# A change to a kernel

A Trainium2 kernel in Tile. Each change is traced through the code before it is run; then its result is given, and at the end why.

## The inputs

From the reference program:

~~~python
D_MODEL = 1024
BATCH = 1
SEQ = 1024
DEPTH = 1
D_RNN = 1024
RNN_BLOCKS = 8
RNN_BLOCK_W = D_RNN // RNN_BLOCKS
CONV_W = 4
LRU_C = 8.0
N_HEADS = 8
QK_NOPE = 128
QK_ROPE = 64
QK_DIM = QK_NOPE + QK_ROPE
V_DIM = 128
Q_LORA = 256
KV_LORA = 256
ROPE_THETA = 10000.0
Q_BLOCK = 128
N_GROUPS = 8
EXPERTS_PER_GROUP = 8
N_EXPERTS = N_GROUPS * EXPERTS_PER_GROUP
TOP_K = 2
D_EXPERT = 256
MOE_BLOCK = 128
EPS = 1e-6
IN_SPLITS = (D_RNN, D_RNN, Q_LORA, KV_LORA, QK_ROPE, D_MODEL, D_MODEL)
D_IN = D_RNN + D_RNN + Q_LORA + KV_LORA + QK_ROPE + D_MODEL + D_MODEL
kernel_name = "hybrid_rglru_mla_hiermoe_block"
~~~

The reference program's inputs, by name, type and shape:

~~~text
x: float32 [1, 1024, 1024]
positions: int32 [1, 1024]
norm1_g: float32 [1, 1024]
w_in: float32 [1, 1024, 4672]
conv_w: float32 [1, 4, 1024]
conv_b: float32 [1, 1024]
lru_wa: float32 [1, 8, 128, 128]
lru_ba: float32 [1, 1024]
lru_wx: float32 [1, 8, 128, 128]
lru_bx: float32 [1, 1024]
lru_lambda: float32 [1, 1024]
w_rnn_o: float32 [1, 1024, 1024]
q_norm_g: float32 [1, 256]
w_uq: float32 [1, 256, 1536]
kv_norm_g: float32 [1, 256]
w_ukv: float32 [1, 256, 2048]
qk_norm_q_g: float32 [1, 192]
qk_norm_k_g: float32 [1, 192]
w_mla_o: float32 [1, 1024, 1024]
w_out: float32 [1, 1024, 1024]
norm2_g: float32 [1, 1024]
router_wg: float32 [1, 1024, 8]
router_bg: float32 [1, 8]
router_we: float32 [1, 1024, 64]
router_be: float32 [1, 64]
exp_w1: float32 [1, 64, 1024, 256]
exp_w3: float32 [1, 64, 1024, 256]
exp_w2: float32 [1, 64, 256, 1024]
~~~

## The kernel

This version passes the check below. Parts that the changes do not touch are left out, as marked.

~~~python
import contextlib
import math
from contextlib import ExitStack
import numpy as np
import concourse.bass as bass
import concourse.tile as tile
from concourse import mybir
from concourse._compat import with_exitstack
F32 = mybir.dt.float32
F32R = mybir.dt.float32r
BF16 = mybir.dt.bfloat16
I32 = mybir.dt.int32
U32 = mybir.dt.uint32
AF = mybir.ActivationFunctionType
ALU = mybir.AluOpType
AX = mybir.AxisListType
PSUM = bass.MemoryType.PSUM
DRAM = bass.MemoryType.DRAM
S = 1024
D = 1024
NB = S // 128
KD = D // 128
H = 8
DN = 128
DR = 64
DQ = DN + DR
DV = 128
LQ = 256
EPS = 1e-6
CQ0 = 2048
NC3 = 576
NG = 8
# ... lines 33 to 39 stand in the diff
RB = 2
JI = 6
def f32v(ap):
    return ap.bitcast(F32)
@with_exitstack
def block_kernel(ctx, tc, x, positions, norm1_g, w_in, conv_w, conv_b, lru_wa, lru_ba, lru_wx,
                 lru_bx, lru_lambda, w_rnn_o, q_norm_g, w_uq, kv_norm_g, w_ukv, qk_norm_q_g,
                 qk_norm_k_g, w_mla_o, w_out, norm2_g, router_wg, router_bg, router_we, router_be,
                 exp_w1, exp_w3, exp_w2, out):
    nc = tc.nc
    x = x[0]
    out = out[0]
    positions = positions[0]
    (norm1_g, w_in, conv_w, conv_b, lru_wa, lru_ba, lru_wx, lru_bx, lru_lambda, w_rnn_o, q_norm_g,
     w_uq, kv_norm_g, w_ukv, qk_norm_q_g, qk_norm_k_g, w_mla_o, w_out, norm2_g, router_wg,
     router_bg, router_we, router_be, exp_w1, exp_w3, exp_w2) = [
        a[0] for a in (norm1_g, w_in, conv_w, conv_b, lru_wa, lru_ba, lru_wx, lru_bx, lru_lambda,
                       w_rnn_o, q_norm_g, w_uq, kv_norm_g, w_ukv, qk_norm_q_g, qk_norm_k_g,
                       w_mla_o, w_out, norm2_g, router_wg, router_bg, router_we, router_be,
                       exp_w1, exp_w3, exp_w2)]
    def pool_of(**kw):
        if kw.get("space") is not DRAM:
# ... lines 62 to 76 left out
    nc.gpsimd.affine_select(out=ident, in_=ident, compare_op=ALU.not_equal, fill=1.0, base=0,
                            pattern=[[-1, 128]], channel_multiplier=1)
    def rsqrt(out_ap, in_ap, n, cnt):
# ... lines 80 to 82 left out
        yi = tiny.tile([128, n], I32, name="rs_i")
        eng.tensor_single_scalar(yi, vh.bitcast(I32), 1, op=ALU.logical_shift_right)
# ... lines 85 to 100 left out
    def mm3(ps, lh, ll, rh, rl, start, stop):
        nc.tensor.matmul(ps, lh, rh, start=start, stop=False)
        nc.tensor.matmul(ps, lh, rl, start=False, stop=False)
        nc.tensor.matmul(ps, ll, rh, start=False, stop=stop)
# ... lines 105 to 112 left out
    def halt():
        while opened:
            opened.pop().release()
# ... lines 116 to 133 left out
    posi = early.tile([8, 128], I32, name="posi")
    g1b = early.tile([128, D], F32, name="g1b")
# ... lines 136 to 143 left out
    HR = DR // 2
# ... lines 145 to 153 left out
        for tb in range(NB):
# ... lines 155 to 183 left out
    def softplus_consts():
# ... lines 185 to 196 left out
        acc = early.tile([128, 8], F32, name="sp_a")
        nc.vector.memset(acc, 1.0 / 19)
        for n in range(8, -1, -1):
            nc.vector.tensor_tensor(acc, acc, t2, op=ALU.mult)
            nc.vector.tensor_scalar(acc, acc, 1.0 / (2 * n + 1), None, op0=ALU.add)
        nc.vector.tensor_tensor(acc, acc, t, op=ALU.mult)
        mx = early.tile([128, 8], F32, name="sp_m")
        nc.vector.tensor_scalar(mx, lamc, -1.0, 0.0, op0=ALU.mult, op1=ALU.max)
        nc.vector.scalar_tensor_tensor(sp8, acc, 2.0, mx, op0=ALU.mult, op1=ALU.add)
# ... lines 206 to 216 left out
    def prod(ps, w, ah, al):
        wh, wl = w
        for k in range(KD):
            for hf in range(2):
                s_ = slice(hf * 512, hf * 512 + 512)
                nc.tensor.matmul(ps[:, s_], wh[:, k], ah[:, k, s_], start=k == 0, stop=False)
            for hf in range(2):
                s_ = slice(hf * 512, hf * 512 + 512)
                nc.tensor.matmul(ps[:, s_], wh[:, k], al[:, k, s_], start=False, stop=False)
            for hf in range(2):
                s_ = slice(hf * 512, hf * 512 + 512)
                nc.tensor.matmul(ps[:, s_], wl[:, k], ah[:, k, s_], start=False, stop=k == KD - 1)
    with pool_of(name="p1", bufs=2) as p1, pool_of(name="p1w", bufs=1) as p1w, \
# ... lines 230 to 234 left out
        def load_x(tb):
            xts[tb] = p1.tile([128, D], F32, name="xt", bufs=XB)
            nc.sync.dma_start(xts[tb], x[tb * 128:(tb + 1) * 128, :])
        def stage_t(tb):
            xt = xts.pop(tb)
            ss = tiny.tile([128, 1], F32, name="ss")
            u = p1.tile([128, D], F32, name="u", bufs=UB)
            nc.scalar.activation(u, xt, AF.Square, accum_out=ss)
            rs = tiny.tile([128, 1], F32, name="rs")
            rsqrt(rs, ss, 1, D)
# ... lines 245 to 276 left out
        def stage_c(tb):
            cn = cns.pop(tb)
# ... lines 279 to 288 left out
        nc.scalar.dma_start(g1b, bcast(norm1_g, D))
# ... lines 290 to 303 left out
        for tb in range(NB):
# ... lines 305 to 320 left out
        ps = p1c.tile([128, 2, 512], F32, name="pc").rearrange("p a b -> p (a b)")
        prod(ps, load_w(w_in_r[:, :, 0:128]), uTh, uTl)
        nc.scalar.activation(xp0[:, 4:], ps, AF.Copy)
# ... lines 324 to 326 left out
        pt = p1t.tile([128, 512], F32, name="tp")
# ... lines 328 to 331 left out
    def product(w_src, ah, al, pps=pps):
        w = load_w(w_src)
        ps = pps.tile([128, S], F32, name="pp")
        prod(ps, w, ah, al)
        return ps
    with pool_of(name="lw", bufs=2) as lw, pool_of(name="lr", bufs=1) as lr:
# ... lines 338 to 340 left out
        def lru_front(i):
            if i:
                px = product(w_in_r[:, :, i * 128:(i + 1) * 128], uTh, uTl)
            py = product(w_in_r[:, :, 1024 + i * 128:1024 + (i + 1) * 128], uTh, uTl)
# ... lines 345 to 348 left out
            nc.scalar.activation(gl, py, AF.Gelu_apprx_tanh)
# ... lines 350 to 360 left out
            for src, shape, nm in ((wg, [128, 2, 128], "wg"), (xc, [128, S], "xc")):
                hi = lw.tile(shape, F32R, name=nm + "h")
                lo = lw.tile(shape, F32R, name=nm + "l")
# ... lines 364 to 367 left out
        def lru_back(i, st):
            gl, (wgh, wgl, xch, xcl), xc = st
            ba, bx = [pch[:, 40 + 8 * j + i:41 + 8 * j + i] for j in range(2)]
            pg = []
            for a in range(2):
                p_ = pps.tile([128, S], F32, name="pp")
                for n, (w_, x_) in enumerate(((wgh, xch), (wgh, xcl), (wgl, xch))):
                    for hf in range(2):
                        s_ = slice(hf * 512, hf * 512 + 512)
                        nc.tensor.matmul(p_[:, s_], w_[:, a], x_[:, s_], start=n == 0,
# ... lines 378 to 406 left out
    def load_act(pool, pools, src, nm):
        ah = pool.tile([128, KD, S], F32R, name=nm + "h")
        al = pool.tile([128, KD, S], F32R, name=nm + "l")
        for k in range(KD):
            raw = pools.tile([128, S], F32, name="gt")
# ... lines 412 to 422 left out
        c0 = 3648 + n * 128 if n < KD else 2624 + (n - KD) * 128
# ... lines 424 to 435 left out
    def tokens_weights(hp, pool, nm_):
        wq = []
        for nm, src, n in (("q", w_uq_r[:, :, hp * 384:hp * 384 + 384], 384),
                           ("kv", w_ukv_r[:, :, hp * 512:hp * 512 + 512], 512)):
            raw = pool.tile([128, 2, n], F32, name=nm_)
            nc.sync.dma_start(raw, src)
            wh = qw.tile([128, 2, n], F32R, name="wh" + nm)
            wl = qw.tile([128, 2, n], F32R, name="wl" + nm)
# ... lines 444 to 446 left out
        pairs[hp] = {"wq": wq}
# ... lines 448 to 472 left out
    slots, raws = [], {}
# ... lines 474 to 489 left out
    with pool_of(name="hd", bufs=2) as hd, \
# ... lines 491 to 498 left out
        nc.gpsimd.affine_select(out=mask[:, S - 128:S], in_=mask[:, S - 128:S],
                                compare_op=ALU.is_ge, fill=-1.0e30, base=0,
                                pattern=[[-1, 128]], channel_multiplier=1)
        def tokens_start(hp):
            pr = pairs[hp]
            vp = vpo if hp % 2 else vpe
# ... lines 505 to 532 left out
        def tokens_end(pr, hf):
            ssq = pr["ssq"][:, hf * 4:hf * 4 + 4]
            nc.vector.tensor_tensor(ssq[:, :, 2:4], ssq[:, :, 2:4],
                                    sspe[:, hf * 4:hf * 4 + 4, None].to_broadcast([128, 4, 2]),
# ... lines 537 to 542 left out
        gpq = gpe[:, 0][:, None, :].to_broadcast([128, 4, DR])
        def head_chain(pr, j, hf, eng=nc.gpsimd):
# ... lines 545 to 548 left out
            eng.tensor_tensor(ks[:, :, j], ks[:, :, j], rk.to_broadcast([128, 4, DN]),
                                    op=ALU.mult)
            kp = tm.tile([128, 4, 2, DR], F32, name="kp", bufs=2)
            for d in range(2):
                eng.tensor_tensor(kp[:, :, d], kro_, rk.to_broadcast([128, 4, DR]),
                                        op=ALU.mult)
            qp = tm.tile([128, 4, 2, DR], F32, name="qp", bufs=2)
            xg = tm.tile([128, 4, DR], F32, name="xg")
            eng.tensor_tensor(xg, qs[:, :, j, DN:DQ], gpq, op=ALU.mult)
            x1, x2_ = xg[:, :, 0:HR], xg[:, :, HR:DR]
            for a, b, sl_, op in ((x1, x2_, slice(0, HR), ALU.subtract),
                                  (x2_, x1, slice(HR, DR), ALU.add)):
# ... lines 561 to 567 left out
        def head_T(pr, j, hf, which):
            if ("t", j) not in pr:
                pr["t", j] = {nm: hd.tile([128, S], F32R, name=nm)
                              for nm in ("qnh", "qnl", "knh", "knl", "qpe", "kph", "kpl")}
# ... lines 572 to 575 left out
            s_ = slice(hf * 512, hf * 512 + 512)
# ... lines 577 to 583 left out
            if which < 2:
                a, b = (("qnh", "qnl"), ("knh", "knl"))[which]
                gcol = pch[:, 64 + which:65 + which]
                nc.scalar.activation(t[a][:, s_], pt, AF.Copy, scale=gcol)
                nc.vector.scalar_tensor_tensor(t[b][:, s_], pt, gcol, f32v(t[a][:, s_]),
                                               op0=ALU.mult, op1=ALU.subtract)
            elif which == 2:
                hi_of(t["qpe"][:, s_], pt)
                lo_of(t["qpe"][64:128, s_], pt[64:128], t["qpe"][64:128, s_], nc.vector)
            else:
                hi_of(t["kph"][:, s_], pt)
                lo_of(t["kpl"][0:64, s_], pt[0:64], t["kph"][0:64, s_], nc.vector)
        Ps = {}
        quads = {}
        def attn_a(h, qb):
# ... lines 599 to 602 left out
            ps = sps.tile([128, S], F32, name="s")
            w = e if e <= 512 else e // 2
            nw = e // w
            psv = ps.rearrange("p (a b) -> p a b", b=512)[:, 0:nw, 0:w]
# ... lines 607 to 624 left out
        def attn_b(h, qb):
            P = Ps.pop((h, qb))
            o0 = (qb % 2) * 128
            for w in range(qb // 4 + 1):
# ... lines 629 to 637 left out
                hi_of(ph_[:, 0:n, o0:o0 + 128], pt[:, 0:n])
                lo_of(pl_[:, 0:n, o0:o0 + 128], pt[:, 0:n], ph_[:, 0:n, o0:o0 + 128], nc.vector)
        def attn_c(h, g):
# ... lines 641 to 644 left out
            for kb in range(last + 1):
                o0 = 128 if kb == last else 0
                ph_, pl_ = quads[h, g, kb // 4]
                mm3(po[:, o0:256], vh[:, kb], vl[:, kb], ph_[:, kb % 4, o0:256],
                    pl_[:, kb % 4, o0:256], kb == 0, kb == last)
# ... lines 650 to 662 left out
        def bg_work(h):
            hp, j = divmod(h, 2)
# ... lines 665 to 679 left out
            if j == 0:
                if hp + 1 < H // 2:
                    tokens_weights(hp + 1, pp, "P")
                transposes(pairs[hp], 1, 0)
                transposes(pairs[hp], 1, 1)
                if hp + 1 < H // 2:
                    pr = pairs[hp + 1]
                    add(0.0, tokens_start, hp + 1)
# ... lines 688 to 691 left out
            elif hp + 1 < H // 2:
                pr = pairs[hp + 1]
# ... lines 694 to 730 left out
        for n in range(len(seq) + LA):
# ... lines 732 to 746 left out
            if n < len(seq):
                while bg and done / total <= mdone:
# ... lines 749 to 751 left out
                    bg.pop(0)
                    f(*a)
                    done += c
    xs_d = dram.tile([S, D], F32, name="xs_d")
    NT_ = NE // 2
    tab_d = dram.tile([128 * NT_, 4], F32, name="tab_d")
    slots, wp0 = slots
    xgp = open_pool(name="xgp", bufs=1)
# ... lines 760 to 765 left out
    def load_wo(pool, k):
        t = pool.tile([128, 2, D], F32R, name=f"wo{k}")
# ... lines 768 to 771 left out
    for h in range(OE, H):
        hi = xgp.tile([128, S], F32R, name=f"x{2 * (h - OE)}")
        lo = xgp.tile([128, S], F32R, name=f"x{2 * (h - OE) + 1}")
# ... lines 775 to 782 left out
    for i in range(KD):
        if i + 2 < KD:
            load_w2(wp0 if (i + 2) % 3 == 0 else wpool, i + 2, raw_())
        w = w2s.pop(i)
# ... lines 787 to 791 left out
        for k in range(KD):
            for a, b in ((0, 0), (0, 1), (1, 0)):
                for hf in range(2):
                    s_ = slice(hf * 512, hf * 512 + 512)
                    nc.tensor.matmul(pb[:, s_], w[:, a, k], oT[k][b][:, s_],
# ... lines 797 to 805 left out
    close_pool(wpool)
    close_pool(wp0)
    rt = open_pool(name="rt", bufs=1, side="right")
    iota512 = const.tile([128, 512], F32, name="cs")
    nc.gpsimd.iota(iota512, pattern=[[1, 512]], base=0, channel_multiplier=0,
                   allow_small_or_imprecise_dtypes=True)
    eid_all = rt.tile([128, NB, 2], F32, name="eid_all")
    gate_all = rt.tile([128, NB, 2], F32, name="gate_all")
    ov_all = rt.tile([128, NB, 2], F32, name="ov_all")
    rst_all = rt.tile([128, NB], F32, name="rst_all")
    jint = rt.tile([128, 1], I32, name="jint")
    jpos = rt.tile([128, NB * 2], F32, name="jpos")
    jrecs = rt.tile([128, NB * 2, 4], F32, name="jrecs")
    tokid = rt.tile([128, NB], F32, name="tokid")
    nc.gpsimd.iota(tokid, pattern=[[128, NB]], base=0, channel_multiplier=1,
                   allow_small_or_imprecise_dtypes=True)
    tri = rt.tile([128, 128], BF16, name="tri")
    nc.gpsimd.memset(tri, 1.0)
    nc.gpsimd.affine_select(out=tri, in_=tri, compare_op=ALU.is_gt, fill=0.0, base=0,
# ... lines 825 to 838 stand in the diff
    nc.gpsimd.memset(tin[:, :, 0:1], BIG)
    nc.gpsimd.memset(tin[:, :, 3:4], BIG)
    nc.gpsimd.tensor_scalar(tokb, tokid, BIG, None, op0=ALU.add)
    nc.sync.dma_start(tab_d.rearrange("(p a) c -> p (a c)", p=128),
                      tin.rearrange("p a c -> p (a c)"))
    g2col = const.tile([128, KD], F32, name="g2col")
    nc.gpsimd.dma_start(g2col, norm2_g.rearrange("(p k) -> p k", k=KD))
# ... lines 846 to 856 stand in the diff
            pool_of(name="r", bufs=2, side="right") as rp, \
            pool_of(name="xps", bufs=2, space=PSUM) as xps, \
            pool_of(name="t2ps", bufs=2, space=PSUM) as t2ps, \
            pool_of(name="rps", bufs=1, space=PSUM) as rps:
        wr = wo.tile([128, KD, 72], F32, name="wr")
        nc.gpsimd.dma_start(wr[:, :, 0:8], router_wg.rearrange("(k p) c -> p k c", p=128))
        nc.gpsimd.dma_start(wr[:, :, 8:72], router_we.rearrange("(k p) c -> p k c", p=128))
        rb = wo.tile([128, 72], F32, name="rb")
        nc.gpsimd.dma_start(rb[:, 0:8], bcast(router_bg, 8))
        nc.gpsimd.dma_start(rb[:, 8:72], bcast(router_be, 64))
# ... lines 867 to 875 stand in the diff
                nc.sync.dma_start(xt, x[tb * 128:tb * 128 + 128, :])
                ms = (xo if tb % 2 else xe).tile([128, 2, KD, 128], F32R, name="ms")
                for kh in range(2):
                    ksl = slice(kh * 4, kh * 4 + 4)
                    src = mg[tb // 2][:, ksl, tb % 2 * 128:tb % 2 * 128 + 128]
                    early_ = tb == 0 and kh == 0
                    with tc.high_priority(offset=tc.tile_snap_priority() - marks["b"] + 1) \
                            if early_ else contextlib.nullcontext():
                        hi_of(ms[:, 0, ksl], src)
                        lo_of(ms[:, 1, ksl], src, ms[:, 0, ksl], nc.vector)
                blk[tb] = xt, ms, xps.tile([128, D], F32, name="px")
            xt, ms, px = blk[tb]
            for k in range(*((0, 2), (2, KD))[half]):
                for a, b in ((0, 0), (0, 1), (1, 0)):
                    for hf in range(2):
                        s_ = slice(hf * 512, hf * 512 + 512)
                        nc.tensor.matmul(px[:, s_], ms[:, a, k], wos[k][:, b, s_],
                                         start=k == 0 and a + b == 0, stop=k == KD - 1 and a == 1)
        def route(tb):
            xt, ms, px = blk.pop(tb)
# ... lines 896 to 903 stand in the diff
            warm(30, tri)
            ss = tiny.tile([128, 2], F32, name="ss")
            for hf in range(2):
                s_ = slice(hf * 512, hf * 512 + 512)
                nc.vector.tensor_tensor(xt[:, s_], xt[:, s_], px[:, s_], op=ALU.add)
                junk = wo.tile([128, 512], BF16, name="junk", bufs=2)
                nc.scalar.activation(junk, xt[:, s_], AF.Square, accum_out=ss[:, hf:hf + 1])
            nc.scalar.dma_start(xs_d[tsl, :], xt)
            nc.scalar.dma_start(out[tsl, :], xt)
            nc.vector.tensor_tensor(ss[:, 0:1], ss[:, 0:1], ss[:, 1:2], op=ALU.add)
            rec = rp.tile([128, 2, 4], F32, name="rec", bufs=4)
            nc.vector.memset(rec, 0.0)
            rst = rst_all[:, tb:tb + 1]
            rsqrt(rst, ss[:, 0:1], 1, D)
            nc.vector.tensor_copy(rec[:, :, 2], rst.to_broadcast([128, 2]))
            nc.vector.tensor_copy(rec[:, :, 0], tokid[:, tb:tb + 1].to_broadcast([128, 2]))
            uT2 = xgp.tile([128, KD, 128], F32, name=f"x{3 + tb % 2}")
            for hf in range(2):
                pt = t2ps.tile([128, 4, 128], F32, name="tp")
# ... lines 923 to 929 left out
            if tb:
                first_tile(*blk["late"])
            if tb == 0:
                nc.gpsimd.tensor_tensor(wr, wr, g2c[:, :, None].to_broadcast([128, KD, 72]),
# ... lines 934 to 937 left out
            lg = rp.tile([128, 72], F32, name="lg")
            nc.vector.scalar_tensor_tensor(lg, pl, rst, rb, op0=ALU.mult, op1=ALU.add)
            gm8 = rp.tile([128, 8], F32, name="gm8")
            gi8 = rp.tile([128, 8], U32, name="gi8")
            nc.vector.max(gm8, lg[:, 0:8])
            nc.vector.max_index(gi8, gm8, lg[:, 0:8])
            gif = rp.tile([128, 1], F32, name="gif")
            nc.vector.tensor_copy(gif, gi8[:, 0:1])
            if tb < NB - 1:
                yield
            last = tb == NB - 1
            pk = pks[:, 0:64]
            ohg = rp.tile([128, 8], F32, name="ohg")
            nc.vector.tensor_scalar(ohg, iota512[:, 0:8], gif, None, op0=ALU.is_equal)
            em = rp.tile([128, 8, 8], F32, name="em")
            nc.vector.tensor_tensor(em, lg[:, 8:72].rearrange("p (g e) -> p g e", g=8),
                                    ohg[:, :, None].to_broadcast([128, 8, 8]), op=ALU.mult)
            ein = rp.tile([128, 8], F32, name="ein")
            nc.vector.reduce_sum(ein, em.rearrange("p g e -> p e g"), axis=AX.X)
            e8 = rp.tile([128, 8], F32, name="e8")
            ei8 = rp.tile([128, 8], U32, name="ei8")
            nc.vector.max(e8, ein)
            nc.vector.max_index(ei8, e8, ein)
            eif = rp.tile([128, 2], F32, name="eif")
            nc.vector.tensor_copy(eif, ei8[:, 0:2])
            eid = eid_all[:, tb]
            nc.vector.scalar_tensor_tensor(eid, gif.to_broadcast([128, 2]), 8.0, eif, op0=ALU.mult,
                                           op1=ALU.add)
            gB = rp.tile([128, 2], F32, name="gB")
# ... lines 967 to 969 left out
            nc.vector.scalar_tensor_tensor(gB, gB, -BIG, tokb[:, tb:tb + 1].to_broadcast([128, 2]),
                                           op0=ALU.mult, op1=ALU.add)
            oh = rp.tile([128, 2, 64], F32, name="oh")
            nc.vector.tensor_tensor(oh, iota512[:, 0:64][:, None, :].to_broadcast([128, 2, 64]),
                                    eid[:, :, None].to_broadcast([128, 2, 64]), op=ALU.is_equal)
            oh64 = rp.tile([128, 64], BF16, name="oh64")
            nc.vector.tensor_tensor(oh64, oh[:, 0], oh[:, 1], op=ALU.add)
            if tb:
                nc.tensor.matmul(pk, ones, acc, start=True, stop=False)
            nc.tensor.matmul(pk, tri, oh64, start=tb == 0, stop=True)
            warm(25, oh64)
            ngm = rp.tile([128, 1], F32, name="ngm")
            nc.vector.tensor_scalar(ngm, gm8[:, 0:1], -1.0, None, op0=ALU.mult)
            ge = rp.tile([128, 8], F32, name="ge")
            gs = rp.tile([128, 1], F32, name="gs")
            nc.scalar.activation(ge, lg[:, 0:8], AF.Exp, bias=ngm, accum_out=gs)
            nem = rp.tile([128, 1], F32, name="nem")
            nc.vector.tensor_scalar(nem, e8[:, 0:1], -1.0, None, op0=ALU.mult)
            ee = rp.tile([128, 2], F32, name="ee")
            nc.scalar.activation(ee, e8[:, 0:2], AF.Exp, bias=nem)
            hi4 = rp.tile([128, 1], F32, name="hi4")
            nc.vector.tensor_scalar(hi4, gif, 4.0, float(64 * NT_ - 4), op0=ALU.is_ge, op1=ALU.mult)
            nc.vector.tensor_tensor(hi4, hi4, gif, op=ALU.add)
            ps_ = rp.tile([128, 2], F32, name="ps_")
            nc.vector.tensor_scalar(ps_, eif, 4.0, hi4, op0=ALU.mult, op1=ALU.add)
            m1 = rp.tile([128, 2, 64], F32, name="m1")
            nc.vector.tensor_tensor(m1, oh, pk[:, None, :].to_broadcast([128, 2, 64]),
                                    op=ALU.mult)
            re = rp.tile([128, 2], F32, name="re")
            nc.vector.reduce_sum(re, m1, axis=AX.X)
            ovf = ov_all[:, tb]
# ... lines 1001 to 1009 stand in the diff
            for j in range(2):
                nc.vector.tensor_tensor(rec[:, j, 3:4], gB[:, j:j + 1], oB[:, 1 - j:2 - j],
                                        op=ALU.min)
            rec0 = rp.tile([128, 2, 4], F32, name="rec0")
            for c in (0, 3):
                nc.vector.tensor_scalar(rec0[:, :, c], rec[:, :, c], -BIG, None, op0=ALU.add)
            den = rp.tile([128, 1], F32, name="den")
            nc.vector.scalar_tensor_tensor(den, ee[:, 0:1], ee[:, 1:2], gs, op0=ALU.add,
                                           op1=ALU.mult)
            nc.vector.reciprocal(den, den)
# ... lines 1020 to 1035 stand in the diff
                sc = nc.gpsimd.indirect_dma_start(
                    out=tab_d, out_offset=bass.IndirectOffsetOnAxis(ap=pos, axis=0),
                    in_=rec[:, j], in_offset=None, bounds_check=128 * NT_ - 1, oob_is_err=False)
# ... lines 1039 to 1044 stand in the diff
                rest = route(tb - 1)
                next(rest)
            product(tb, 1)
            if tb:
                for _ in rest:
                    pass
        for _ in route(NB - 1):
            pass
    close_pool(wop)
    w1_r = exp_w1.rearrange("e (p k) f -> e p k f", k=KD)
    w3_r = exp_w3.rearrange("e (p k) f -> e p k f", k=KD)
    w2_r = exp_w2.rearrange("e (p k) c -> e p k c", k=2)
# ... lines 1057 to 1072 stand in the diff
    st = {}
    nw = [0]
# ... lines 1075 to 1083 stand in the diff
        if c < OE:
            return slots.tile([128, 2048], F32, name=f"c{c}")
        if c < OE + 4:
# ... lines 1087 to 1107 stand in the diff
                for o in others:
                    tc.declare_no_dep(ins.ins, o.ins, reason="their rows differ")
        moved.setdefault(t, []).append(ins)
# ... lines 1111 to 1119 stand in the diff
            pt = ps.tile([128, 4, 128], F32, name=pname)
            for kk in range(4):
                nc.tensor.transpose(pt[:, kk, 0:n], x_r[:, hf * 4 + kk], ident[0:n, 0:n])
            nc.vector.tensor_tensor(
                xT[:, hf * 4:hf * 4 + 4, 0:n], pt[:, :, 0:n],
                g2col[:, hf * 4:hf * 4 + 4, None].to_broadcast([128, 4, n]), op=ALU.mult)
    def select(t):
        xT = rows_("T").rearrange("p (k t) -> p k t", k=KD)
        features(st["xg", t], 128, xT, cps, "c")
        st["xT", t] = xT
    def load(t, srcs):
        for src in srcs:
            for j in range(2):
                c = wchunk()
                nc.sync.dma_start(c, src[expert_of(t, j)].rearrange("p k f -> p (k f)"))
                st.setdefault(("w", t), []).append(c)
    def load_halves(t):
        cs = [wchunk() for j in range(4)]
        st["w", t] += cs
        for hf in range(2):
# ... lines 1140 to 1143 left out
        for s_ in (slice(0, 512), slice(512, 1024)):
            for j, c in enumerate(cs[2:]):
                nc.sync.dma_start(c.rearrange("p (k c) -> p k c", k=2)[:, :, s_],
                                  w2_r[expert_of(t, j), :, :, s_])
    def gated(ph, rst, hs):
        nc.scalar.activation(hs, ph[:, 0:256], AF.Silu, scale=rst)
        nc.vector.scalar_tensor_tensor(hs, ph[:, 256:512], rst, hs, op0=ALU.mult, op1=ALU.mult)
    def gemm1(t):
        xT = st.pop(("xT", t))
        w = st["w", t]
        ph = hps.tile([128, 512], F32, name="ph")
        for wi in range(2):
            for k in range(KD):
                for j in range(2):
                    nc.tensor.matmul(
                        ph[64 * j:64 * j + 64, wi * 256:wi * 256 + 256],
# ... lines 1160 to 1162 left out
        hs = eh.tile([128, 256], F32, name="hs")
        gated(ph, rec_of(t, 2), hs)
        st["hs", t] = hs
    def turn(t):
        hs = st.pop(("hs", t))
        pt = tps2.tile([128, 2, 128], F32, name="pt")
        for kk in range(2):
            nc.tensor.transpose(pt[:, kk], hs.rearrange("t (p k) -> t k p", k=2)[:, kk], ident)
        hT = eh.tile([128, 2, 128], F32, name="hT")
        nc.scalar.activation(hT, pt, AF.Copy)
        st["hT", t] = hT
    def gemm2(t):
        hT = st.pop(("hT", t))
        w2 = st["w", t][4:]
        xo = st["xg", t]
        for hf in range(2):
            py = yps.tile([128, 512], F32, name="py")
            for kk in range(2):
                for j in range(2):
                    o_ = kk * D + hf * 512
                    nc.tensor.matmul(py[64 * j:64 * j + 64], hT[:, kk, 64 * j:64 * j + 64],
                                     w2[j][:, o_:o_ + 512], start=kk == 0, stop=kk == 1)
# ... lines 1185 to 1192 stand in the diff
        ohv = const.tile([128, P2, 64], BF16, name="kro")
        nc.vector.tensor_tensor(ohv, i64, eidf[:, :, None].to_broadcast([128, P2, 64]),
# ... lines 1195 to 1202 stand in the diff
        pt = cps.tile([128, 512], F32, name="c")
        for tb in range(NB):
            for b in range(tb):
                nc.tensor.matmul(pk[:, tb], ones, ohb[:, b], start=b == 0, stop=False)
            nc.tensor.matmul(pk[:, tb], tri, ohb[:, tb], start=tb == 0, stop=True)
        for b in range(NB):
            nc.tensor.matmul(pt[:, 0:64], ones, ohb[:, b], start=b == 0, stop=b == NB - 1)
        m = rows_("T").rearrange("p (a e) -> p a e", e=64)
        m4 = m.rearrange("p (a b) e -> p a b e", b=2)
        for j in range(2):
            nc.vector.tensor_tensor(m4[:, :, j], oh4[:, :, j], pk, op=ALU.mult)
        ro = jt[:, 0:P2]
        nc.vector.reduce_sum(ro, m, axis=AX.X)
        nji = jt[:, 192:256].bitcast(I32)
        nc.vector.tensor_scalar(nji, pt[:, 0:64], 63.0, None, op0=ALU.add)
        nc.vector.tensor_single_scalar(nji, nji, 6, op=ALU.logical_shift_right)
        njf = jt[:, 256:320]
        nc.vector.tensor_copy(njf, nji)
        inc = jt[:, 320:384]
        nc.vector.tensor_tensor_scan(inc, onef, njf, 0.0, op0=ALU.mult, op1=ALU.add)
        nc.vector.tensor_scalar(jint, inc[:, 63:64], -1.0, 0.0, op0=ALU.add, op1=ALU.max)
        nc.vector.tensor_tensor(inc, inc, njf, op=ALU.subtract)
        nc.vector.tensor_tensor(m, ohv, inc[:, None, :].to_broadcast([128, P2, 64]), op=ALU.mult)
        bs = jt[:, 384:384 + P2]
        nc.vector.reduce_sum(bs, m, axis=AX.X)
        nc.vector.scalar_tensor_tensor(ro, bs, 64.0, ro, op0=ALU.mult, op1=ALU.add)
        nc.vector.scalar_tensor_tensor(ro, ovfl, BIG, ro, op0=ALU.mult, op1=ALU.add)
        nc.vector.tensor_scalar(jpos, ro, -BIG, None, op0=ALU.add)
        nc.vector.memset(jrecs, 0.0)
        r4 = jrecs.rearrange("p (a b) c -> p a b c", b=2)
        for j in range(2):
            nc.vector.tensor_scalar(r4[:, :, j, 0], tokid, -BIG, None, op0=ALU.add)
            nc.vector.tensor_copy(r4[:, :, j, 3], rst_all)
        nc.vector.tensor_copy(jrecs[:, :, 1], gate_all.rearrange("p a b -> p (a b)"))
        nc.vector.tensor_copy(jrecs[:, :, 2], eidf)
    def job_rec(jp, ps, op, onm):
        pt = ps.tile([128, 512], F32, name="c")
        for c in range(4):
            oh = op.tile([128, 4, 64], F32, name=onm)
            c4 = slice(c * 4, c * 4 + 4)
            nc.vector.tensor_tensor(oh, iota512[:, 0:64][:, None, :].to_broadcast([128, 4, 64]),
                                    jpos[:, c4][:, :, None].to_broadcast([128, 4, 64]),
                                    op=ALU.is_equal)
            for q in range(4):
                nc.tensor.matmul(pt[0:64, 0:4], oh[:, q], jrecs[:, c * 4 + q],
                                 start=c + q == 0, stop=c + q == 6)
        rec = jp.tile([64, 4], F32, name="jrec")
        nc.vector.tensor_copy(rec, pt[0:64, 0:4])
        nc.vector.tensor_scalar(rec[:, 0:1], rec[:, 0:1], BIG, None, op0=ALU.add)
        ji = jp.tile([64, 2], I32, name="ji")
        nc.vector.tensor_copy(ji[:, 0:1], rec[:, 0:1])
        nc.vector.tensor_copy(ji[:, 1:2], rec[:, 2:3])
# ... lines 1255 to 1266 stand in the diff
            t = wtile()
# ... lines 1268 to 1277 stand in the diff
        ph = ps[1].tile([128, 512], F32, name=pname[1])
        for wi in range(2):
            for k in range(KD):
# ... lines 1281 to 1298 stand in the diff
                o_ = kk * D + hf * 512
# ... lines 1300 to 1311 stand in the diff
    for t in range(NT_):
        if t == 1:
# ... lines 1314 to 1320 stand in the diff
        gather_out(t)
        if t == JI:
            next(job)
        if 3 <= t + 2 < NT_ - 1:
            load(t + 2, (w1_r, w3_r, w2_r))
        elif t + 2 == NT_ - 1:
            load(t + 2, (w1_r,))
            load_halves(t + 2)
        if t in (JI + 2, JI + 3):
            next(job)
# ... lines 1331 to 1340 stand in the diff
    gemm2(NT_ - 1)
    scatter(NT_ - 1)
    for p_ in (cps, yps, tps2, hps, eh, eg, ew):
# ... lines 1344 to 1351 stand in the diff
            rec, ji = job_rec(jb, jps, jb, "joh")
            wn = iter(range(8))
            def wt():
                return jb.tile([128, 2048], F32, name=f"jw{next(wn)}")
            for _ in job_run(rec, ji, jb, wt, (jps, jps, jps, jpy), ("c", "ph", "pt", "py"),
                             jbt.get):
                pass
    halt()
_INS = ["x", "positions", "norm1_g", "w_in", "conv_w", "conv_b", "lru_wa", "lru_ba", "lru_wx",
        "lru_bx", "lru_lambda", "w_rnn_o", "q_norm_g", "w_uq", "kv_norm_g", "w_ukv",
        "qk_norm_q_g", "qk_norm_k_g", "w_mla_o", "w_out", "norm2_g", "router_wg", "router_bg",
        "router_we", "router_be", "exp_w1", "exp_w3", "exp_w2"]
def kernel(**inputs):
    import concourse.bacc as bacc
    from concourse.bass_utils import run_bass_kernel_spmd
    nc = bacc.Bacc("TRN2", target_bir_lowering=False, num_devices=1)
    arrays, args = {}, []
    for name in _INS:
        a = np.ascontiguousarray(inputs[name])
        arrays[f"in_{name}_dram"] = a
        args.append(nc.dram_tensor(f"in_{name}_dram", a.shape, mybir.dt.from_np(a.dtype),
                                   kind="ExternalInput").ap())
    args.append(nc.dram_tensor("out_0_dram", (1, S, D), F32, kind="ExternalOutput").ap())
# ... lines 1375 to 1378 left out
~~~

## The check

Each version is built for the chip and then run in the instruction-level simulator with its race detector on. The run must end, and the outputs must be finite and agree with the reference within bounds. A version can fail by a data race, a semaphore race, a deadlock, NaN or inf, wrong values, a read of memory that it has not written, or a refusal by the build. The simulator fills memory that was never written with NaN and refuses most reads of bytes that still belong to an earlier tile. Tile gives a tile its slot at its first write; tiles of one tag take their slots in the order in which the code first writes them, while other ready work may be reordered; a deadlock over slots is found when the kernel is built.

## Change 1, to the kernel above

~~~diff
--- before.py
+++ after.py
@@ -33,7 +33,7 @@
 NE = 64
 DE = 256
 BIG = 1048576.0
-NW = 19
+NW = 20
 PMS = [6]*10
 JQ = 7
 WB = (1, 2)
@@ -825,14 +825,13 @@
                             pattern=[[1, 128]], channel_multiplier=-1)
     ones = rt.tile([128, 128], BF16, name="ones")
     nc.gpsimd.memset(ones, 1.0)
-    rec_0 = rt.tile([128, 4], F32, name="rec_0")
-    tok_0 = rt.tile([128, 2], I32, name="tok_0")
+    rec_0 = rt.tile([128, 2, 4], F32, name="rec_0")
+    tok_0 = rt.tile([128, 2, 2], I32, name="tok_0")
     nc.gpsimd.memset(rec_0, 0.0)
-    nc.gpsimd.memset(rec_0[:, 0:1], BIG)
-    nc.gpsimd.memset(rec_0[:, 3:4], BIG)
+    nc.gpsimd.memset(rec_0[:, :, 0:4:3], BIG)
     tokb = rt.tile([128, NB], F32, name="tokb")
-    iota0 = rt.tile([128, 128], F32, name="iota0")
-    nc.gpsimd.iota(iota0, pattern=[[NT_, 128]], base=0, channel_multiplier=0,
+    iota0 = rt.tile([128, 256], F32, name="iota0")
+    nc.gpsimd.iota(iota0, pattern=[[1, 2], [NT_, 128]], base=0, channel_multiplier=0,
                    allow_small_or_imprecise_dtypes=True)
     tin = rt.tile([128, NT_, 4], F32, name="tin")
     nc.gpsimd.memset(tin, 0.0)
@@ -846,11 +845,24 @@
     g2c = const.tile([128, KD], F32, name="g2c")
     nc.gpsimd.dma_start(g2c, norm2_g.rearrange("(k p) -> p k", p=128))
     blk = {}
+    ring = {}
+    pools = {}
     def rows_in(xg, at, src=xs_d):
-        return nc.gpsimd.indirect_dma_start(
+        return tc.keep_in_program_order(nc.gpsimd.indirect_dma_start(
             out=xg, out_offset=None, in_=src,
             in_offset=bass.IndirectOffsetOnAxis(ap=at, axis=0),
-            bounds_check=S - 1, oob_is_err=False)
+            bounds_check=S - 1, oob_is_err=False))
+    def rows_(kind):
+        i = ring[kind] = ring.get(kind, -1) + 1
+        if kind == "T":
+            return xgp.tile([128, D], F32, name=f"x{3 + i % 2}")
+        nm = ("x2", "x0", "o0", "o1", "x1")[i % 5]
+        xg = (xgp if nm[0] == "x" else pools["eg"]).tile([128, D], F32, name=nm)
+        if i < 5:
+            m = nc.gpsimd.memset(xg, 0.0)
+            if i > 1:
+                tc.keep_in_program_order(m)
+        return xg
     with pool_of(name="xe", bufs=1, side="right") as xe, \
             pool_of(name="xo", bufs=1, side="right") as xo, \
             pool_of(name="wo", bufs=1, side="right") as wo, \
@@ -867,9 +879,13 @@
         pks = rps.tile([128, 512], F32, name="pk")
         acc = wo.tile([128, 64], BF16, name="acc")
         def first_tile(oh0, rec):
-            for j in range(2):
-                nc.tensor.matmul(pks[:, 128:132], oh0[:, j], rec[:, j], start=j == 0, stop=j == 1)
-            nc.vector.tensor_tensor(rec_0, rec_0, pks[:, 128:132], op=ALU.add)
+            for t in range(2):
+                for j in range(2):
+                    nc.tensor.matmul(pks[:, 128 + 4 * t:132 + 4 * t],
+                                     oh0[:, j, t * 128:t * 128 + 128], rec[:, j], start=j == 0,
+                                     stop=j == 1)
+            r_ = rec_0.rearrange("p t c -> p (t c)")
+            nc.vector.tensor_tensor(r_, r_, pks[:, 128:136], op=ALU.add)
         def product(tb, half):
             if half == 0:
                 xt = xgp.tile([128, D], F32, name=f"x{tb % 3}")
@@ -896,8 +912,7 @@
             tsl = slice(tb * 128, tb * 128 + 128)
             if tb == NB - 1:
                 blk["warm"] = xps.tile([128, D], F32, name="px")
-                blk["xg"] = xgp.tile([128, D], F32, name="x2")
-                nc.gpsimd.memset(blk["xg"], 0.0)
+                blk["xg"] = [rows_("x") for t in range(2)]
             def warm(n, lhsT):
                 for _ in range(n if tb == NB - 1 else 0):
                     nc.tensor.matmul(blk["warm"][0:lhsT.shape[1], 0:128], lhsT, ones, start=True, stop=True)
@@ -1001,9 +1016,9 @@
             nc.vector.tensor_scalar(ovf, re, 64.0, None, op0=ALU.is_ge)
             nc.vector.scalar_tensor_tensor(ps_, re, float(NT_), ps_, op0=ALU.mult, op1=ALU.add)
             nc.vector.scalar_tensor_tensor(ps_, ovf, BIG, ps_, op0=ALU.mult, op1=ALU.add)
-            oh0 = rp.tile([128, 2, 128], F32, name="oh0")
-            nc.vector.tensor_tensor(oh0, iota0[:, None, :].to_broadcast([128, 2, 128]),
-                                    ps_[:, :, None].to_broadcast([128, 2, 128]), op=ALU.is_equal)
+            oh0 = rp.tile([128, 2, 256], F32, name="oh0")
+            nc.vector.tensor_tensor(oh0, iota0[:, None, :].to_broadcast([128, 2, 256]),
+                                    ps_[:, :, None].to_broadcast([128, 2, 256]), op=ALU.is_equal)
             oB = rp.tile([128, 2], F32, name="oB")
             nc.vector.scalar_tensor_tensor(oB, ovf, -BIG, tokb[:, tb:tb + 1].to_broadcast([128, 2]),
                                            op0=ALU.mult, op1=ALU.add)
@@ -1020,16 +1035,6 @@
             nc.vector.tensor_scalar(gate_all[:, tb], ee, den, None, op0=ALU.mult)
             nc.vector.tensor_copy(rec[:, :, 1], gate_all[:, tb])
             nc.vector.tensor_copy(rec0[:, :, 1:3], rec[:, :, 1:3])
-            if tb == NB - 1:
-                first_tile(oh0, rec0)
-                blk["tok"] = nc.vector.tensor_copy(tok_0, rec_0[:, 0:4:3])
-                blk["g0"] = rows_in(blk["xg"], tok_0[:, 0:1])
-                warm(30, oh64)
-            blk["late"] = oh0, rec0
-            if tb == 0:
-                nc.vector.tensor_copy(acc, oh64)
-            else:
-                nc.vector.tensor_tensor(acc, acc, oh64, op=ALU.add)
             for j in range(2):
                 pos = rp.tile([128, 1], I32, name=f"pos{j}", bufs=4)
                 nc.vector.tensor_copy(pos, ps_[:, j:j + 1])
@@ -1039,6 +1044,17 @@
                 for o in blk.setdefault("tab", []):
                     tc.declare_no_dep(sc.ins, o.ins, reason="each pair has a row of its own")
                 blk["tab"].append(sc)
+            if tb == NB - 1:
+                first_tile(oh0, rec0)
+                blk["tok"] = nc.vector.tensor_copy(tok_0, rec_0[:, :, 0:4:3])
+                for t in range(2):
+                    rows_in(blk["xg"][t], tok_0[:, t, 0:1])
+                warm(30, oh64)
+            blk["late"] = oh0, rec0
+            if tb == 0:
+                nc.vector.tensor_copy(acc, oh64)
+            else:
+                nc.vector.tensor_tensor(acc, acc, oh64, op=ALU.add)
         for tb in range(NB):
             product(tb, 0)
             if tb:
@@ -1057,16 +1073,15 @@
     P2 = NB * 2
     ew = open_pool(name="ew", bufs=1)
     eg = open_pool(name="eg", bufs=1)
+    pools["eg"] = eg
     eh = open_pool(name="eh", bufs=2)
     hps = open_pool(name="hps", bufs=2, space=PSUM)
     tps2 = open_pool(name="tps2", bufs=1, space=PSUM)
     yps = open_pool(name="yps", bufs=2, space=PSUM)
     cps = open_pool(name="cps", bufs=3, space=PSUM)
-    onef = eg.tile([128, 64], F32, name="onef")
-    nc.gpsimd.memset(onef, 1.0)
     rec_all = eg.tile([128, NT_, 4], F32, name="rec_all")
-    nc.gpsimd.dma_start(rec_all.rearrange("p a c -> p (a c)"),
-                      tab_d.rearrange("(p a) c -> p (a c)", p=128))
+    tc.keep_in_program_order(nc.gpsimd.dma_start(rec_all.rearrange("p a c -> p (a c)"),
+                                                 tab_d.rearrange("(p a) c -> p (a c)", p=128)))
     toki = eg.tile([128, 2, NT_], I32, name="toki")
     for j in range(2):
         nc.vector.tensor_copy(toki[:, j], rec_all[:, :, 3 * j])
@@ -1075,9 +1090,9 @@
     def expert_of(t, j):
         return (t % 4 + 4 * j) * 8 + t // 4
     def rec_of(t, c):
-        return rec_0[:, c:c + 1] if t == 0 else rec_all[:, t, c:c + 1]
+        return rec_0[:, t, c:c + 1] if t < 2 else rec_all[:, t, c:c + 1]
     def tok_of(t, j=0):
-        return tok_0[:, j:j + 1] if t == 0 else toki[:, j, t:t + 1]
+        return tok_0[:, t, j:j + 1] if t < 2 else toki[:, j, t:t + 1]
     def wchunk():
         c = nw[0] % NW
         nw[0] += 1
@@ -1087,21 +1102,9 @@
             return mrg.tile([128, 2048], F32, name=f"m{c - OE}")
         return ew.tile([128, 2048], F32, name=f"w{c}")
     moved = {}
-    ring = {}
-    def rows_(kind):
-        i = ring[kind] = ring.get(kind, -1) + 1
-        if kind == "T":
-            return xgp.tile([128, D], F32, name=f"x{3 + i % 2}")
-        i = (i + 1) % 6
-        if 1 <= i <= 3:
-            return eg.tile([128, D], F32, name=f"o{i}")
-        return xgp.tile([128, D], F32, name=f"x{(2, 0, 1)[i % 3]}")
     def gather(t):
-        xg = rows_("x")
-        if t < 6:
-            nc.gpsimd.memset(xg, 0.0)
-        rows_in(xg, tok_of(t))
-        st["xg", t] = xg
+        st["xg", t] = rows_("x")
+        rows_in(st["xg", t], tok_of(t))
     def unordered(ins, t):
         for t2, others in moved.items():
             if (t - t2) % 4:
@@ -1111,9 +1114,9 @@
     def gather_out(t):
         unordered(rows_in(st["xg", t], tok_of(t, 1), out), t)
     def scatter(t):
-        unordered(nc.gpsimd.indirect_dma_start(
+        unordered(tc.keep_in_program_order(nc.gpsimd.indirect_dma_start(
             out=out, out_offset=bass.IndirectOffsetOnAxis(ap=tok_of(t), axis=0),
-            in_=st.pop(("xg", t)), in_offset=None, bounds_check=S - 1, oob_is_err=False), t)
+            in_=st.pop(("xg", t)), in_offset=None, bounds_check=S - 1, oob_is_err=False)), t)
     def features(xg, n, xT, ps, pname):
         x_r = xg[0:n].rearrange("t (p k) -> t k p", k=KD)
         for hf in range(2):
@@ -1185,8 +1188,9 @@
             s_ = slice(hf * 512, hf * 512 + 512)
             nc.vector.scalar_tensor_tensor(xo[:, s_], py, rec_of(t, 1), xo[:, s_],
                                            op0=ALU.mult, op1=ALU.add)
+    pin = tc.keep_in_program_order
     def job_table():
-        ov = eg
+        scr = rows_("x")
         eidf = eid_all.rearrange("p a b -> p (a b)")
         ovfl = ov_all.rearrange("p a b -> p (a b)")
         i64 = iota512[:, 0:64][:, None, :].to_broadcast([128, P2, 64])
@@ -1195,8 +1199,10 @@
                                 op=ALU.is_equal)
         nc.vector.tensor_tensor(ohv, ohv, ovfl[:, :, None].to_broadcast([128, P2, 64]),
                                 op=ALU.mult)
-        ohb = ov.tile([128, NB, 64], BF16, name="ohb")
-        jt = ov.tile([128, 512], F32, name="jt")
+        jt = scr[:, 0:512]
+        ohb = scr[:, 512:768].bitcast(BF16).rearrange("p (a e) -> p a e", a=NB)
+        onef = scr[:, 768:832]
+        nc.vector.memset(onef, 1.0)
         oh4 = ohv.rearrange("p (a b) e -> p a b e", b=2)
         nc.vector.tensor_tensor(ohb, oh4[:, :, 0], oh4[:, :, 1], op=ALU.add)
         pk = cps.tile([128, NB, 64], F32, name="c")
@@ -1255,12 +1261,11 @@
         return rec, ji
     def job_move(ji, t, to_sb):
         at = bass.IndirectOffsetOnAxis(ap=ji[:, 0:1], axis=0)
-        if to_sb:
-            return nc.gpsimd.indirect_dma_start(out=t, out_offset=None, in_=out, in_offset=at,
-                                                bounds_check=S - 1, oob_is_err=False)
-        return nc.gpsimd.indirect_dma_start(out=out, out_offset=at, in_=t, in_offset=None,
-                                            bounds_check=S - 1, oob_is_err=False)
-    def job_run(rec, ji, jp, wtile, ps, pname, rows):
+        i, o = (None, at) if to_sb else (at, None)
+        return pin(nc.gpsimd.indirect_dma_start(out=t if to_sb else out, out_offset=i,
+                                                in_=out if to_sb else t, in_offset=o,
+                                                bounds_check=S - 1, oob_is_err=False))
+    def job_run(rec, ji, hp, wtile, ps, pname, rows):
         e = nc.sync.value_load(ji[0:1, 1:2], min_val=0, max_val=NE - 1)
         wts = []
         for src in (w1_r, w3_r, w2_r):
@@ -1268,10 +1273,10 @@
             nc.sync.dma_start(t, src[bass.ds(e, 1)].rearrange("o p k f -> p (o k f)"))
             wts.append(t)
         jx = rows("x")[0:64]
-        nc.gpsimd.indirect_dma_start(
+        pin(nc.gpsimd.indirect_dma_start(
             out=jx, out_offset=None, in_=xs_d,
             in_offset=bass.IndirectOffsetOnAxis(ap=ji[:, 0:1], axis=0),
-            bounds_check=S - 1, oob_is_err=False)
+            bounds_check=S - 1, oob_is_err=False))
         yield
         uT = rows("T").rearrange("p (k t) -> p k t", k=KD)
         features(jx, 64, uT, ps[0], pname[0])
@@ -1281,18 +1286,15 @@
                 nc.tensor.matmul(ph[0:64, wi * 256:wi * 256 + 256], uT[:, k, 0:64],
                                  wts[wi][:, k * 256:k * 256 + 256], start=k == 0,
                                  stop=k == KD - 1)
-        hs = jp.tile([64, 256], F32, name="jhs")
+        hs = hp.tile([128, 256], F32, name="hs")[0:64]
         gated(ph[0:64], rec[:, 3:4], hs)
         yield
         pt = ps[2].tile([128, 2, 128], F32, name=pname[2])
         for kk in range(2):
             nc.tensor.transpose(pt[:, kk, 0:64], hs.rearrange("t (p k) -> t k p", k=2)[:, kk],
                                 ident[0:64, 0:64])
-        hT = jp.tile([128, 2, 64], F32, name="jhT")
+        hT = hp.tile([128, 2, 128], F32, name="hT")[:, :, 0:64]
         nc.scalar.activation(hT, pt[:, :, 0:64], AF.Copy)
-        yield
-        jo = jx
-        job_move(ji, jo, True)
         for hf in range(2):
             py = ps[3].tile([128, 512], F32, name=pname[3])
             for kk in range(2):
@@ -1300,12 +1302,15 @@
                 nc.tensor.matmul(py[0:64], hT[:, kk], wts[2][:, o_:o_ + 512], start=kk == 0,
                                  stop=kk == 1)
             s_ = slice(hf * 512, hf * 512 + 512)
-            nc.vector.scalar_tensor_tensor(jo[:, s_], py[0:64], rec[:, 1:2], jo[:, s_],
-                                           op0=ALU.mult, op1=ALU.add)
+            nc.vector.tensor_scalar(jx[:, s_], py[0:64], rec[:, 1:2], None, op0=ALU.mult)
+        yield
+        jo = rows("xo" if rows != rows_ else "x")[0:64]
+        job_move(ji, jo, True)
+        nc.vector.tensor_tensor(jo, jo, jx, op=ALU.add)
         job_move(ji, jo, False)
         yield
-    st["xg", 0] = blk["xg"]
-    gather(1)
+    for t in range(2):
+        st["xg", t] = blk["xg"][t]
     for t in range(3):
         load(t, (w1_r, w3_r, w2_r))
     select(0)
@@ -1314,7 +1319,7 @@
             with tc.issue_after(blk["tok"].ins):
                 job_table()
             jrec, ji = job_rec(eg, cps, const, "kro")
-            job = job_run(jrec, ji, eg, wchunk, (cps, hps, tps2, yps), ("c", "ph", "pt", "py"),
+            job = job_run(jrec, ji, eh, wchunk, (cps, hps, tps2, yps), ("c", "ph", "pt", "py"),
                           rows_)
         if t + 2 < NT_:
             gather(t + 2)
@@ -1331,10 +1336,10 @@
         gemm1(t)
         if t + 1 < NT_:
             select(t + 1)
-        if t:
-            turn(t - 1)
-            gemm2(t - 1)
-            scatter(t - 1)
+        for u in ((0,) if t == 0 else (t - 1,) if t > 1 else ()):
+            turn(u)
+            gemm2(u)
+            scatter(u)
         if t == JI + 4:
             next(job)
     turn(NT_ - 1)
@@ -1344,8 +1349,10 @@
         close_pool(p_)
     with pool_of(name="jb", bufs=1) as jb, pool_of(name="jps", bufs=1, space=PSUM) as jps, \
             pool_of(name="jpy", bufs=2, space=PSUM) as jpy:
-        jbt = {n: jb.tile([128, D], F32, name="j" + n) for n in ("x", "T")}
-        nc.gpsimd.memset(jbt["x"], 0.0)
+        jbt = {n: jb.tile([128, D], F32, name="j" + n) for n in ("x", "T", "xo")}
+        for n in ("x", "xo"):
+            nc.gpsimd.memset(jbt[n], 0.0)
+        pin = lambda i: i
         nj = nc.values_load(jint[0:1, 0:1], min_val=0, max_val=NE + 32)
         with tc.For_i(0, nj) as it:
             nc.vector.tensor_scalar(jpos, jpos, -64.0, None, op0=ALU.add)
~~~

### Trace

1. The diff, hunk by hunk.
- `NW` 19 to 20: one more 8 KiB weight chunk in `ew`.
- `rec_0` becomes [128,2,4], `tok_0` [128,2,2], `iota0` [128,256]: two tiles are precomputed.
- `rows_in` is kept in program order. `rows_` moves up, with ring ("x2","x0","o0","o1","x1").
- `first_tile` writes `pks[:, 128:136]`.
- `route(NB-1)` takes two rows from the ring. `oh0` grows. The table scatters now precede the first gathers.
- `pools["eg"]` is set and `onef` leaves `eg`. `rec_of` and `tok_of` use `rec_0`/`tok_0` for t < 2.
- `gather` and `scatter` lose the old ring and are pinned.
- `job_table` puts `jt`, `ohb` and `onef` in one ring row, `scr`.
- `job_run` takes `hs`/`hT` from `eh`, multiplies into `jx`, and takes a second row `jo`.
- The main loop turns tile 0 at t=0, none at t=1, then t-1.
- The tail pool gains `jxo`, and `pin` becomes the identity.

2. Two precomputed tiles. The iota pattern `[[1, 2], [NT_, 128]]` gives t + 32p for t in 0..1. `ps_` holds a table row, partition p times 32 plus tile, so columns t*128..t*128+127 of `oh0` select tile t. The slice `oh0[:, j, t*128:t*128+128]` is [128,128] and `rec[:, j]` is [128,4], so the outputs fall in columns 128:132 and 132:136. Both groups share one bank, but the first ends at its j=1 matmul before the second starts. The second start clears written bits, not data, per the Trainium skill's PSUM page, so the first result stays readable. `pk` in columns 0:64 is a finished group too, and its data also survives. The add reads one PSUM operand. Shapes match: [128,8] on both sides.

3. Early ring rows. Index 0 is `x2` and index 1 is `x0`, both from `xgp`. `product` gave `x{tb % 3}`: x2 last at tb=5, x0 at tb=6, x1 at tb=7. `route(6)` is run to its end before `route(7)` starts, so the older holders have all their readers earlier in the code. `pools["eg"]` is first needed at index 2, in `gather(2)`, after `pools["eg"] = eg`. Indices 0 to 4 touch each of the five names once and each gets a memset, so in these first uses skipped out-of-bounds rows hold zeros.

4. Space. `ew` gains 8 KiB. Removed from `eg` per partition: one row of 4 KiB (three `o` rows become two), `jt` 2 KiB, `ohb` 1 KiB, `onef` 256 B, `jhs` 1 KiB, `jhT` 512 B, together 8.75 KiB. `oh0` gains 1 KiB in each of two buffers of `rp`, and `iota0` 512 B. The growth outside the swap is small.

5. Does the weight ring stall? Tiles 0, 1, 2 take chunks 0..17. `load(3)` at t=1 takes 18, 19, 0..3; tile 0's last reader is `gemm2(0)` at t=0. `load(4)` at t=2 takes 4..9, reaching tile 1's 6..9, whose last reader is `gemm1(1)` at t=1. Those matmuls need none of the new chunks, so they drain and the loads follow.

6. The row ring over the loop, counted by hand for "x":
- 0 and 1: `route(7)`, x2 and x0.
- t=0: `gather(2)` is 2, o0.
- t=1: `scr` is 3, o1; `gather(3)` is 4, x1.
- t=2: `gather(4)` is 5, x2; tile 0 was scattered at t=0.
- t=3: `gather(5)` is 6, x0; tile 1 was scattered at t=2.
- t=4: `gather(6)` is 7, o0; tile 2 was scattered at t=3.
- t=5: `gather(7)` is 8, o1; `scr` had its last reads in `job_table`.
- t=6: `gather(8)` is 9, x1; tile 3 was scattered at t=4.
Up to here each reused name has all its readers earlier in the code.

7. The job's rows. With `JI = 6`, `if t == JI: next(job)` runs after `gather(8)`. It reaches `jx = rows("x")[0:64]`: index 10, 10 % 5 = 0, name `x2`. Tile 4 held it and was scattered at t=5. Then t=7: `gather(9)` is 11, x0; t=8: `gather(10)` is 12, o0; t=9: `gather(11)` is 13, o1; t=10: `gather(12)` is 14, x1. Their former holders (tiles 5, 6, 7, 8) were scattered at t=6, 7, 8, 9.

8. Which segment runs when? The yields are: after the gather into `jx`; after `gated`; after the multiply `nc.vector.tensor_scalar(jx[:, s_], py[0:64], ...)`; after the final move. The calls come at t=6, t=8, t=9 (`t in (JI + 2, JI + 3)`) and t=10 (`if t == JI + 4`). The fourth call therefore runs `jo = rows("xo" if rows != rows_ else "x")[0:64]`. In the main loop `rows` is `rows_`, so the kind is "x" and the index is 15. 15 % 5 = 0, so the name is `x2`, the same tag as `jx`.

9. Is `jx` finished then? `xgp = open_pool(name="xgp", bufs=1)` gives tag `x2` one slot. `jo` gets that slot at its first write, `job_move(ji, jo, True)`. The slot is free only once all accesses to `jx` are done. The next line, `nc.vector.tensor_tensor(jo, jo, jx, op=ALU.add)`, reads `jx`, and it also reads `jo`, so it must follow the move. The move waits for the release of `jx`, the release waits for the add, and the add waits for the move. That is a cycle, whatever the order of other work.

10. Could a miscount undo this? The callers of `rows_("x")` are the two in `route`, the one in `job_table`, one in each `gather`, and the two in `job_run`. `select`, `m` and `uT` use "T", which has its own counter. Four gathers (t=7, 8, 9, 10) lie between `jx` and `jo`, making exactly five steps in a ring of five. The previous code had `jo = jx`, and the tail loop uses the distinct `jbt` rows "x" and "xo", so only this in-loop job meets the collision.

11. Remaining places. `hs[0:64]` and `hT[:, :, 0:64]` from `eh` match the matmul shapes. `ohb` as 256 fp32 columns bitcast to BF16 gives 512 = 8*64 elements, matching its rearrange. `onef` is written by a memset before the scan. `pin = lambda i: i` rebinds the closure only before the tail, where a pinned order across the loop is not wanted.

12. Weighing. The precomputed tiles, the ring reuse by gathers and the space swap all close. The `x2` tag demanded for `jo` while `jx` still has a later reader is a slot cycle certain on every schedule, and it is met while the kernel is being built, before any simulated run. The forecast is a deadlock over slots.

Verdict before the run: it deadlocks (chance of passing: 3 in 100).

### Result

The version deadlocked.

~~~text
DeadlockException: Deadlock detected!
Tile o0_12025 (needed by I-12028, InstDMACopy from kernel.py::851) is waiting for a slot of tag 'o0' (without tag= or offset=, a tile's tag is its name) of pool 'eg' (bufs=1); all of that tag's slots are held by o0_11619.
Tile o1_12113 (needed by I-12116, InstDMACopy from kernel.py::851) is waiting for a slot of tag 'o1' (without tag= or offset=, a tile's tag is its name) of pool 'eg' (bufs=1); all of that tag's slots are held by o1_11740.
Tile x1_12201 (needed by I-12204, InstDMACopy from kernel.py::851) is waiting for a slot of tag 'x1' (without tag= or offset=, a tile's tag is its name) of pool 'xgp' (bufs=1); all of that tag's slots are held by x1_11841.
Tile x2_11929 (needed by I-11932, InstDMACopy from kernel.py::1265) is waiting for a slot of tag 'x2' (without tag= or offset=, a tile's tag is its name) of pool 'xgp' (bufs=1); all of that tag's slots are held by x2_11446.
Tile x0_12377 (needed by I-12380, InstDMACopy from kernel.py::851) is waiting for a slot of tag 'x0' (without tag= or offset=, a tile's tag is its name) of pool 'xgp' (bufs=1); all of that tag's slots are held by x0_11937.
Tile py_12186 (needed by I-12187, InstMatmult from kernel.py::1186) is waiting for a slot of tag 'py' (without tag= or offset=, a tile's tag is its name) of pool 'yps' (bufs=2); all of that tag's slots are held by py_12098, py_12104.
Tile w19_12208 (needed by I-12209, InstDMACopy from kernel.py::1137) is waiting for a slot of tag 'w19' (without tag= or offset=, a tile's tag is its name) of pool 'ew' (bufs=1); all of that tag's slots are held by w19_11856.
Tile c0_12210 (needed by I-12211, InstDMACopy from kernel.py::1137) is waiting for a slot of tag 'c0' (without tag= or offset=, a tile's tag is its name) of pool 'slots' (bufs=1); all of that tag's slots are held by c0_11858.
[cut]
~~~

## Trying a fix

Steps 8 to 10 found it: x2_11929, needed by I-11932 at kernel.py::1265 in `job_move`, is `jo`, and the holder x2_11446 is `jx`. The other printed waits follow; the list is cut. `jo` needs a free row that no gather still uses, at the same trip.

~~~diff
--- before.py
+++ after.py
@@ -857,5 +857,5 @@
         if kind == "T":
             return xgp.tile([128, D], F32, name=f"x{3 + i % 2}")
-        nm = ("x2", "x0", "o0", "o1", "x1")[i % 5]
+        nm = ("x2", "x0", "o0", "o1", "x1")[(31 - i if i in (15, 16) else i) % 5]
         xg = (xgp if nm[0] == "x" else pools["eg"]).tile([128, D], F32, name=nm)
         if i < 5:
~~~

Index 15, `jo`, now takes `x0`, whose tile 9 is scattered earlier in trip 10. Index 16, `gather(13)`, takes `x2` after the add has read `jx`. Later, index 20 finds tile 13 scattered and index 21 finds `jo` moved out. No memory is added and the job keeps its place among the accesses to `out`. The risk is a fault hidden by this deadlock, such as the space total or the shared `hs` slots. Chance of passing: 82 in 100.

The patched version passed the check.

The run confirms that the swapped names clear the slot cycle, and no second fault showed; the patched version was not run on a chip. Taking `x0` for `jo` and `x2` for `gather(13)` cures the fault and keeps the two-row job and its place at t=10. It gives up the plain rotation: the constants 15, 16 and 31 hold only for this `JI` and this order of ring requests. The forecast's worries, the space total and the `hs` slots, did not come true.

## Why change 1 failed

A slot is given at a tile's first write and is free again only after the last access to its former tile. An instruction that reads two tiles therefore needs two slots, and pool `xgp` has `bufs=1` for each name. The rule comes from how slots are given and from the printed add. Before the change `jo = jx` made the job use one row, so no second slot was asked for while the first was still read.

On a chip. The build stops while the instructions are being ordered, so no program exists and nothing reaches a chip.

The trace in hindsight. Steps 7 to 10 decided it and hold: the ring count, the call that runs the fourth segment, and the add that reads both rows. The patched version differs only in which names indices 15 and 16 receive, so its pass settles for the check the matters closed in steps 2 to 6, among them the precomputed tiles, the space swap and the weight ring. Step 11's "a pinned order across the loop is not wanted" was a guess about intent and decided nothing.

To carry over. When a change makes two rows from one rotating ring of single-slot tags live together, count every ring request between them, at the loop trips where each generator segment really runs. If the distance is a multiple of the ring length and some access to the first row has to wait for the second row's first write, as the add that reads both rows does here, the build deadlocks.
